# A change to a kernel

A Trainium2 kernel in raw Bass. Each change is traced through the code before it is run; then its result is given, and at the end why.

## The inputs

From the reference program:

~~~python
D_MODEL = 1024
BATCH = 1
SEQ = 256
DEPTH = 2
N_MIXERS = 4
EPS = 1e-6
Q_BLOCK = 128
CHUNK = 128
MLA_HEADS = 8
MLA_NOPE = 128
MLA_ROPE = 64
MLA_V = 128
MLA_Q_LORA = 384
MLA_KV_LORA = 256
ROPE_THETA = 10000.0
DIFF_HEADS = 8
DIFF_HD = D_MODEL // (2 * DIFF_HEADS)
MLSTM_HEADS = 8
MLSTM_QK = D_MODEL // 2 // MLSTM_HEADS
MLSTM_V = D_MODEL // MLSTM_HEADS
RET_HEADS = D_MODEL // 256
RET_QK = 256
RET_V = 2 * D_MODEL // RET_HEADS
FFN_HIDDEN = 2816
CONV_W = 3
DEPTH_2 = 1
HEAD_DIM = 64
MOBA_HEADS = 8
MOBA_BLOCK = 256
MOBA_TOPK = 3
DSA_HEADS = 8
DSA_MAX_TOPK = 256
IDX_HEADS = 8
IDX_DIM = 64
N_GROUPS = 4
EXPERTS_PER_GROUP = 8
N_EXPERTS = N_GROUPS * EXPERTS_PER_GROUP
EXPERT_TOPK = 2
EXPERT_FF = 512
DISPATCH_BLOCK = 256
Q_CHUNK = 128
RMS_EPS = 1e-6
NEG = -1e30
MOBA_WIDTH = MOBA_HEADS * HEAD_DIM
DSA_WIDTH = DSA_HEADS * HEAD_DIM
IDX_SCALE = (IDX_HEADS * IDX_DIM) ** -0.5
IN_COLS = sum(IN_SIZES)
SPLIT_POINTS = tuple(int(v) for v in np.cumsum(IN_SIZES)[:-1])
def setup_inputs(seed=0):
    out = dict(first_inputs(seed))
    for name, value in second_inputs(seed + 1).items():
        if name != "x":
            out[name + "_2"] = value
    return out
def setup_inputs(seed=0):
    import zlib
    import numpy as np
    out = dict(_drawn_inputs(seed))
    spreads = {}
    factors = {'ffn_conv_b': 3.262,
     'diff_subln_g': 3.859,
     'g_mix_2': 4.96,
     'g_ffn_2': 4.033,
     'b_group_2': 8.0,
     'b_expert_2': 8.0,
     'g_final_2': 2.836}
    for name, (base, spread) in spreads.items():
        noise = np.random.default_rng([zlib.crc32(name.encode()), seed]).standard_normal(out[name].shape)
        drawn = base * np.exp(spread * noise) if base else spread * noise
        out[name] = __import__('jax').numpy.asarray(drawn.astype(out[name].dtype))
    for name, factor in factors.items():
        out[name] = (out[name] * factor).astype(out[name].dtype)
    return out
~~~

## The kernel

This version passes the check below. Parts that the changes do not touch are left out, as marked.

~~~python
from contextlib import ExitStack
import numpy as np
import concourse.bass as bass
from concourse import mybir
F32 = mybir.dt.float32
F32R = mybir.dt.float32r
I32 = mybir.dt.int32
ALU = mybir.AluOpType
ACT = mybir.ActivationFunctionType
AX = mybir.AxisListType.X
P = 128
S = 256
NT = S // P
D = 1024
KT = D // P
# ... lines 16 to 31 left out
CAP = 64
ROUNDS = S // CAP
# ... lines 34 to 38 left out
HALF = 2048
SLOTS = 8
TURN_PAIRS = 4
# ... lines 42 to 68 left out
def plan():
    G, A, BANK, TURN = {}, {}, [], []
# ... lines 71 to 113 left out
    def mla_beside(s):
# ... lines 115 to 117 left out
        elif s == 2:
            groups("mla_kv1", 4, [7, 4, 5, 6])
        elif s == 3:
            groups("mla_qrt3", 1, [7])
        elif s == 4:
            groups("par", 3, [4, 5, 6])
        elif s == 6:
# ... lines 125 to 130 left out
    def diff_beside(s):
# ... lines 132 to 135 left out
        elif s in (1, 3, 5):
            groups(f"diff_q{s}", 1, [6])
        elif s == 7:
# ... lines 139 to 168 left out
def build(nc, A, cst, out):
    G, A_, BANK, TURNS, W = plan()
    ctx = ExitStack()
    with ctx:
        def sb(name, shape, dt=F32):
            return ctx.enter_context(nc.sbuf_tensor(name, shape, dt))
        def sem(name):
            return ctx.enter_context(nc.semaphore(name))
# ... lines 177 to 180 left out
        ring = sb("ring", [P, 3 * RING, HALF])
# ... lines 182 to 185 left out
        gpre, gpost = sb("gpre", [P, D]), sb("gpost", [P, D])
# ... lines 187 to 189 left out
        h = sb("h", [P, NT, D])
        xn = sb("xn", [P, NT, D])
        with nc.sbuf_tensor("xh", [P, KT, S], F32R) as xh, nc.sbuf_tensor("xl", [P, KT, S], F32R) as xl:
            pass
        xspare = sb("xspare", [P, 2 * HALF])
# ... lines 195 to 201 left out
        def r3(ap, **k):
            return ap.rearrange("p (a b) -> p a b", **k)
        qT, kT = r3(view(0, 2048), b=S), r3(view(2048, 2048), b=S)
        vtok = r3(view(4096, 2048), b=D)
        otok = r3(view(6144, 2048), b=D)
        sc_sb = view(8192, 2048).rearrange("p (c j t k) -> p c j t k", c=2, j=2, t=NT)
        rt = r3(view(8192, 1024), b=512)
        qrT = r3(view(9216, 1024), b=S)
        rr = r3(view(10240, 1024), b=512)
        pT = view(10240, 1024).rearrange("p (c k q) -> p c k q", c=2, k=NT)
        krT = view(11264, 256)
        mla_rr = r3(view(6144, 1024), b=512)
        scratch = view(11520, 128)
        pr_sb = xn[:, :, :].rearrange("p a (b c) -> p (a b) c", c=NT * S)
        def prob(hd, j, maps, t, k0=0, n=S):
            return pr_sb[:, (maps * hd + j) % 4, t * S + k0:t * S + k0 + n]
        def duo(x, j, t, k0=0, n=S):
            i = (2 * x + j) % 6
            at = S * t + k0
            return pr_sb[:, i, at:at + n] if i < 4 else gpost[:, 512 * (i - 4) + at:512 * (i - 4) + at + n]
        cqn, ckvn = r3(view(0, 2 * QL), b=QL), r3(view(2048, NT * KVL), b=KVL)
        krr = r3(view(4096, NT * P), b=P)
        cq, ckv = (xh[:, 0:3], xl[:, 0:3]), (xh[:, 3:5], xl[:, 3:5])
        qaT, kaT = r3(view(0, 1024), b=S), r3(view(1024, 1024), b=S)
        qbT, kbT = r3(view(2048, 1024), b=S), r3(view(3072, 1024), b=S)
        va, vb = r3(view(6144, 1024), b=512), r3(view(7168, 1024), b=512)
        qiT, kiT = qrT, krT
        score = sb("score", [P, NT, S])
        selm = r3(prow[:, 0:4, :].rearrange("p a b -> p (a b)"), b=S)
        work = [score[:, :, :], selm]
        tanh_of = [view(4096, 2048), view(0, 2048)]
        diag = r3(view(7168, NT * P), b=P)
        scale_row = lamp[:, :, :].rearrange("p a b -> p (a b)")
        fbuf = [[view((3 * b + x) * S, S) for x in range(3)] for b in range(4)]
        cpar = view(24 * S, 64).rearrange("p (a b c) -> p a b c", a=4, b=2)
        XgT = r3(view(0, KT * P), b=P)
        hid = view(1024, EF)
        silu = view(1536, EF)
        hidT = r3(view(2048, EF), b=P)
        Sel = view(2560, NT * 2 * CAP).rearrange("p (t e c) -> p t e c", t=NT, e=2)
        selT = sb("selT", [P, 2, NT, P], F32R)
        yh, yl = (y[:, :, :].rearrange("p a b -> p (a b)") for y in (hh, hl))
        gate, posm, mask = (r3(view(10240 + 64 * n, NT * NE), b=NE) for n in range(3))
        lg = r3(view(10432, NT * 36), b=36)
        rb = view(10504, 512)
        gpair = r3(view(11016, NT * 2), b=2)
        gslot = view(11020, 1)
        xT = r3(view(4096, 2048), b=S)
        flag = sb("flag", [P, 1], I32)
        wi, top8 = sb("wi", [P, NT, 8]), sb("top8", [P, NT, 8])
        ss_o, rs_o = sb("ss_o", [P, 16]), sb("rs_o", [P, 16])
        w4, g_top, g_first = rb[:, 0:4], rb[:, 4:6], rb[:, 6:8]
        r_minus, r_sums, r_scale = rb[:, 8:12], rb[:, 12:16], rb[:, 16:18]
        top_of, two_of = r3(rb[:, 32:48], b=8), r3(rb[:, 48:64], b=8)
        g_hot, g_not, g_exp = (r3(rb[:, 64 + 8 * n:72 + 8 * n], b=NG) for n in range(3))
        e_of, e_left, e_exp = (r3(rb[:, 128 + 64 * n:192 + 64 * n], b=NE) for n in range(3))
        bank_full = [sem(f"bank_full{b}") for b in range(8)]
        bank_moved = [sem(f"bank_moved{b}") for b in range(8)]
        arrived, second_half = [sem(f"arrived{c}") for c in range(SLOTS)], sem("second_half")
        slots_used = sem("slots_used")
        piece_here = [sem(f"piece_here{b}") for b in range(RING)]
        high_ready, low_ready, pieces_used = sem("high_ready"), sem("low_ready"), sem("pieces_used")
        x_high = sem("x_high")
        gpre_here, gpost_here = sem("gpre_here"), sem("gpost_here")
        s_const, s_tables, s_rows, s_x, s_gains, s_mla = (
            sem(n) for n in ("s_const", "s_tables", "s_rows", "s_x", "s_gains", "s_mla"))
        vec = sem("vec")
        h_ready, h_squares = sem("h_ready"), sem("h_squares")
        eps_set, sums_ready, guessed = sem("eps_set"), sem("sums_ready"), sem("guessed")
        xn_ready, scales_ready = sem("xn_ready"), sem("scales_ready")
        down_squares = sem("down_squares")
        post_squares = sem("post_squares")
        neg_max, exped, probs = sem("neg_max"), sem("exped"), sem("probs")
        pair_squares, logged = sem("pair_squares"), sem("logged")
        o_ready, scored, diag_ready = sem("o_ready"), sem("scored"), sem("diag_ready")
        rectified, gate_scaled = sem("rectified"), sem("gate_scaled")
        lam_dots, lam_exps = sem("lam_dots"), sem("lam_exps")
        up_full, centre, conv_done = sem("up_full"), sem("centre"), sem("conv_done")
        conv_step, g_squared, g_inner, tanhed, g_half, hid_high, hid_ready = (
            sem(n) for n in ("conv_step", "g_squared", "g_inner", "tanhed", "g_half", "hid_high", "hid_ready"))
        params_set, ffn_full = sem("params_set"), sem("ffn_full")
        rows_scaled, row_scale, maxima, logits_exp, mask_ready, flag_ready = (
            sem(n) for n in ("rows_scaled", "row_scale", "maxima", "logits_exp", "mask_ready", "flag_ready"))
        sel_ready, xg_full, xg_ready, h1_full, h3_full, silu_ready, hidden_ready = (
            sem(n) for n in ("sel_ready", "xg_full", "xg_ready", "h1_full", "h3_full", "silu_ready", "hidden_ready"))
        hidT_full, hidT_ready, selT_full, selT_ready, y_full, y_high, y_low, pos_step, moe_full = (
            sem(n) for n in ("hidT_full", "hidT_ready", "selT_full", "selT_ready", "y_full", "y_high", "y_low",
                             "pos_step", "moe_full"))
        last_added, last_squares, last_sums, gained = (
            sem(n) for n in ("last_added", "last_squares", "last_sums", "gained"))
        out_ready, stored = [sem(f"out_ready{t}") for t in range(NT)], sem("stored")
        def full(eng, g):
# ... lines 294 to 298 left out
        slots = [view(6144, 2 * HALF)]
        slots += [pairs_of[tail[2 * x] // 2] for x in range(RING // 2)]
        slots += [pairs_of[RING // 2 + b] for b in tail]
        slots += [xspare[:, :]]
        def slot_of(j, x, e):
            return (6 * j + 2 * x + e) % SLOTS, (6 * j + 2 * x + e) // SLOTS
        def rows_of(j, x, e, k, n):
            return slots[slot_of(j, x, e)[0]][:, n * k:n * k + n]
        def parts(p, k, n):
            return [x[:, p % PARTS, 0:k * n].rearrange("p (k n) -> p k n", k=k) for x in (high, low)]
        def have(eng, j, x, four):
            for e in range(2):
                c, turn = slot_of(j, x, e)
                eng.wait_ge(arrived[c], 48 * four + (16 * turn + 16))
        ident = cs[:, C_ID:C_ID + P]
        caus = r3(cs[:, C_CAUS:C_CAUS + NT * S], b=S)
        dist = r3(cs[:, C_DIST:C_DIST + NT * S], b=S)
        cos = r3(cs[:, C_COS:C_COS + NT * HD], b=HD)
        sin = r3(cs[:, C_SIN:C_SIN + NT * HD], b=HD)
# ... lines 318 to 323 left out
        HALVES = [(t, q) for q in range(2) for t in range(NT)]
        block = ctx.enter_context(nc.Block())
        @block.sync
        def _(sp):
            def load(p, moves, turn=0):
                if p >= RING:
                    sp.wait_ge(low_ready, p - RING + 1 + TURN * turn)
                for dst, src in moves:
                    sp.dma_start(dst, src).then_inc(piece_here[p % RING], 16)
# ... lines 333 to 340 left out
            def rows_on(dst, src):
                sp.dma_start(dst, src.rearrange("(r m) -> r m", m=P)).then_inc(s_rows, 16)
            def pre_gains(n, src):
                if n:
                    sp.wait_ge(xn_ready, 4 * n)
                sp.dma_start(gpre[:, :], src.partition_broadcast(P)).then_inc(gpre_here, 16)
            def post_gains(n, src):
                if n:
                    sp.wait_ge(h_ready, 2 * n)
                for g in range(G["mla_down"], G["mla_down"] + 4) if n == 0 else ():
                    moved(sp, g)
                sp.dma_start(gpost[:, :], src.partition_broadcast(P)).then_inc(gpost_here, 16)
            for t in range(NT):
                sp.dma_start(h[:, t, :], A["x"][0, t * P:t * P + P, :]).then_inc(s_x, 16)
            sp.dma_start(cs[:, C_ID:C_ID + P], cst[:, C_ID:C_ID + P]).then_inc(s_const, 16)
# ... lines 356 to 359 left out
            sp.dma_start(cs[:, P:], cst[:, P:]).then_inc(s_tables, 16)
            sp.dma_start(gpost[:, 0:QL], A["mla_q_norm_g"][0].partition_broadcast(P)).then_inc(s_mla, 16)
            sp.dma_start(gpost[:, QL:QL + KVL], A["mla_kv_norm_g"][0].partition_broadcast(P)).then_inc(s_mla, 16)
# ... lines 363 to 373 left out
            sp.dma_start(lamp[:, :, :].rearrange("p a b -> p (a b)"),
                         A["diff_lambda"][0].rearrange("a b -> (a b)").partition_broadcast(P)).then_inc(s_gains, 16)
            sp.dma_start(br[:, 0:NG], A["b_group_2"][0].partition_broadcast(P)).then_inc(s_gains, 16)
            sp.dma_start(br[:, NG:], A["b_expert_2"][0].partition_broadcast(P)).then_inc(s_gains, 16)
            sp.dma_start(wr[:, :, 0:NG], A["w_group_2"][0].rearrange("(p k) n -> p k n", p=P)).then_inc(s_gains, 16)
            sp.dma_start(wr[:, :, NG:], A["w_expert_2"][0].rearrange("(p k) n -> p k n", p=P)).then_inc(s_gains, 16)
            def square(p, w):
                weights(p, w, [(k, 2, 0, D) for k in range(0, w.shape[0] // P, 2)])
            def ffn_up(p, l, j, turn=0):
                w = A["ffn_w_up"][l].rearrange("(k p) (a n) -> p k a n", p=P, a=2)
                d = raw[:, p % RING, :].rearrange("p (k a n) -> p k a n", a=2, n=P)
                load(p, [(d[:, :, a], w[:, :, a, bass.ds(j * P, P)]) for a in range(2)], turn)
            def ffn_down(p, l, m, turn=0):
                w = A["ffn_w_down"][l].rearrange("(k p) n -> p k n", p=P)
                d = raw[:, p % RING, :].rearrange("p (k n) -> p k n", n=D)
                load(p, [(d[:, x:x + 1], w[:, bass.ds(2 * m + x, 1)]) for x in range(2)], turn)
            def ffn(l, behind):
# ... lines 391 to 398 left out
                with sp.Fori(0, 2) as i:
# ... lines 400 to 409 left out
            for x, name in enumerate(QKV):
# ... lines 411 to 420 left out
            def behind1():
                pre_gains(4, A["g_mix_2"][0])
                post_gains(3, A["norm_g"][1, 3])
            ffn(1, behind1)
            w_in = A["w_in_2"][0]
            weights(W["qi"], w_in, [(0, 3, 3072, 584), (3, 3, 3072, 584), (6, 2, 3072, 584)])
            for name, at in [("qa", 0), ("ka", 512), ("va", 1024), ("qb", 1536), ("kb", 2048), ("vb", 2560)]:
                weights(W[name], w_in[:, at:at + 512], two)
            pre_gains(5, A["g_ffn_2"][0])
            for n in range(8):
                weights(W["gates"] + n, w_in, [(0, KT, 3656 + 256 * n, 256)])
            for x in "ab":
                weights(W["p" + x], A[f"w_proj_{x}_2"][0], [(0, 4, 512 * n, 512) for n in range(2)])
            square(W["wout"], A["w_out_2"][0])
            full(sp, A_["hyb_att"][1][5, 1])
            post_gains(4, A["g_final_2"])
            def vacated(c):
                if c == 0:
                    full(sp, A_["hyb_att"][2][7])
                elif c < 3:
                    sp.wait_ge(low_ready, W["end"] - RING + 2 * c)
                else:
                    sp.wait_ge(pieces_used, W["end"] - RING + min(c - 3, RING - 1) + 1)
            def four_pairs(i, four, begins=False, ends=False):
                for j in range(TURN_PAIRS):
                    for x, name in enumerate(["w1_2", "w3_2", "w2_2"]):
                        w = A[name][0].rearrange("e (p k) n -> p e (k n)", p=P)
                        for e in range(2):
                            c, turn = slot_of(j, x, e)
                            if begins and turn == 0:
# ... lines 451 to 465 stand in the diff
            four_pairs(NP // TURN_PAIRS - 1, NP // TURN_PAIRS - 1, ends=True)
            sp.wait_ge(flag_ready, 1)
            over = sp.value_load(flag[0:1, 0:1], min_val=0, max_val=1)
            with sp.If(over):
                with sp.Fori(1, ROUNDS) as r:
                    with sp.Fori(0, NP // TURN_PAIRS) as i:
                        four_pairs(i, r * (NP // TURN_PAIRS) + i)
            for n in range(2):
                for t in range(NT):
                    sp.wait_ge(out_ready[t], n + 1)
                    sp.dma_start(out[0, t * P:t * P + P, 512 * n:512 * n + 512],
                                 xn[:, t, 512 * n:512 * n + 512]).then_inc(stored, 16)
            sp.wait_ge(stored, 32 * NT)
        @block.gpsimd
        def _(pool):
            def lows(p, n=PIECE, turn=0):
                pool.wait_ge(high_ready, p + 1 + TURN * turn)
                pool.tensor_tensor(low[:, p % PARTS, 0:n], raw[:, p % RING, 0:n], high[:, p % PARTS, 0:n],
                                   ALU.subtract).then_inc(low_ready, 1)
            p = 0
            for l in range(2):
                while p < W[f"ffn{l}"] + 8:
                    lows(p, WIDTH[p])
                    p += 1
                with pool.Fori(0, 2) as i:
                    for x in range(TURN):
                        lows(p + x, turn=i)
                p += 2 * TURN
# ... lines 494 to 499 stand in the diff
            def behind(ins):
                if owed[0]:
                    ins.then_inc(pieces_used, owed[0])
                owed[0] = 0
            def begin(g):
                if TURNS[g]:
                    pe.wait_ge(bank_moved[BANK[g]], TURNS[g])
                return bank[BANK[g]]
            def end(ins, g):
                ins.then_inc(bank_full[BANK[g]], 1)
            def product(out_, a, b, start, stop):
                first = pe.matmul(out_, a[0], b[0], start=start, stop=False)
                pe.matmul(out_, a[0], b[1], start=False, stop=False)
                return first, pe.matmul(out_, a[1], b[0], start=False, stop=stop)
            def transposes(g, blocks):
                b = begin(g)
                at = 0
                for n, src in enumerate(blocks):
                    rows, cols = src.shape[0], src.shape[1]
                    ins = pe.transpose(b[0:cols, at:at + rows], src, ident[0:rows, 0:rows])
                    if n == 0 and len(blocks) > 1:
                        behind(ins)
                    at += rows
                end(ins, g)
            def x_transposed(name, site):
                for q in range(2):
                    for t in range(NT):
                        pe.wait_ge(xn_ready, 4 * site + 2 * q + t + 1)
                        transposes(G[name] + 2 * q + t, [xn[:, t, P * k:P * k + P] for k in range(4 * q, 4 * q + 4)])
                for t in range(NT):
# ... lines 530 to 540 left out
            def by_token(g0, p0, x, k_counts, widths, order=None, k_from=0, k_all=None, x_from=0):
                cols = [(c, t) for c in range(len(widths)) for t in range(NT)]
                group = {ct: g0 + (order(*ct) if order else n) for n, ct in enumerate(cols)}
                k_all = k_all or sum(k_counts)
                k0 = k_from
                for n, ks in enumerate(k_counts):
# ... lines 547 to 565 left out
            def by_feature(g, ws, x, kt):
                b = begin(g)
                for n, w in enumerate(ws):
# ... lines 569 to 687 left out
            def mla_beside(s):
# ... lines 689 to 691 left out
                elif s == 2:
                    keys_values(1, W["up"] + 5)
                elif s == 3:
                    rotated_queries(3)
                elif s == 4:
# ... lines 697 to 700 left out
                elif s in (6, 8, 10):
# ... lines 702 to 713 left out
            def ffn(l):
# ... lines 715 to 727 left out
                def down(p, j, n, turn=0, start=False, stop=False):
                    pe.wait_ge(low_ready, p + 1 + TURN * turn)
                    w = parts(p, 2, D)
                    for x in range(2):
                        pe.wait_ge(hid_ready, n + (n0 + 1 + x))
                        for t in range(NT):
                            for hf in range(2):
                                first, ins = product(bank[4 + 2 * t + hf][:, :],
                                                     [y[:, (j + x) % 4, t * P:t * P + P] for y in (hh, hl)],
                                                     [y[:, x, 512 * hf:512 * hf + 512] for y in w],
# ... lines 738 to 769 left out
            def diff_beside(s):
# ... lines 771 to 774 left out
                elif s in (1, 3, 5):
                    two_heads(G[f"diff_q{s}"], W["qkv"] + 5 + s)
                elif s in (7, 9):
# ... lines 778 to 927 left out
            for t in range(NT):
                for q in range(2):
                    pe.wait_ge(xn_ready, 4 * 5 + 2 * t + q + 1)
                    transposes((G["x5b"] if t else G["x5"]) + q, [xn[:, t, P * k:P * k + P] for k in range(4 * q, 4 * q + 4)])
# ... lines 932 to 948 left out
            def gather(n, first=0, last=KT, frees=0):
                if first == 0:
                    pe.wait_ge(sel_ready, 1 + n)
                for k in range(first, last):
                    for t in range(NT):
                        ins = pe.matmul(bank[2 + k // 4][:, P * (k % 4):P * (k % 4) + P],
                                        xn[:, t, P * k:P * k + P], Sel[:, t].rearrange("p e c -> p (e c)"),
# ... lines 956 to 960 left out
                    if k % 4 == 3:
                        ins.then_inc(xg_full, 1)
            def select_transposed(n):
                pe.wait_ge(xg_ready, 2 + 2 * n)
                for e in range(2):
                    for t in range(NT):
                        ins = pe.matmul(bank[3][CAP * e:CAP * e + CAP, 0:2], Sel[:, t, e, :], gpair[:, t, :],
                                        start=t == 0, stop=t == NT - 1)
                        if e == 0 and t == 0:
                            ins.then_inc(slots_used, 1)
                for t in range(NT):
                    ins = pe.transpose(bank[3][:, P * (1 + t):P * (2 + t)], Sel[:, t].rearrange("p e c -> p (e c)"), ident)
                ins.then_inc(selT_full, 1)
            def scatter(n, hf, odd, start=False, stop=False):
                pe.wait_ge(y_high, 1 + hf + 2 * n)
                pe.wait_ge(y_low, 1 + hf + 2 * n)
                for t in range(NT):
                    for x, y in enumerate((yh, yl)):
                        ins = pe.matmul(bank[4 + 2 * t + hf][:, :], selT[:, odd, t, :], y[:, 512 * hf:512 * hf + 512],
                                        start=start and x == 0, stop=stop and x == 1)
                    if stop:
                        ins.then_inc(moe_full, 1)
            def pair(n, j, four, first=False, opens=False, last=False, start=False, by_halves=False):
                pe.wait_ge(xg_ready, 1 + 2 * n)
                for x, done in enumerate((h1_full, h3_full)):
                    if x and not opens:
                        for hf in range(2):
                            scatter(n - 1, hf, (j - 1) % 2, start=start)
                    for k in range(KT):
                        if k == 4 and x == 0:
# ... lines 991 to 996 stand in the diff
                            if k == 0 and e == 0 and x == 0 and not first:
                                ins.then_inc(slots_used, 1)
                    ins.then_inc(done, 1)
                    if x == 0:
                        select_transposed(n)
                if not last:
                    gather(n + 1, 0, 6, frees=1)
                pe.wait_ge(hidden_ready, 1 + n)
                for k in range(4):
                    ins = pe.transpose(bank[0][:, P * k:P * k + P], hid[:, P * k:P * k + P], ident)
                    if k == 0 and last:
                        ins.then_inc(slots_used, 1)
                ins.then_inc(hidT_full, 1)
                if not last:
# ... lines 1011 to 1028 stand in the diff
            def one_round(base, fours, first=False, behind=None):
                gather(base)
                for j in range(TURN_PAIRS):
                    pair(base + j, j, fours, first=first and j == 0, opens=j == 0, start=j == 1)
                with pe.Fori(1, NP // TURN_PAIRS - 1) as i:
                    for j in range(TURN_PAIRS):
                        pair(base + TURN_PAIRS * i + j, j, fours + i)
                over = behind() if behind else None
                for j in range(TURN_PAIRS):
                    i = NP // TURN_PAIRS - 1
                    pair(base + (TURN_PAIRS * i + j), j, fours + i, last=j == TURN_PAIRS - 1,
                         by_halves=first and j == TURN_PAIRS - 1)
                return over
            def overflow():
                pe.wait_ge(flag_ready, 1)
                return pe.value_load(flag[0:1, 0:1], min_val=0, max_val=1)
            over = one_round(0, 0, first=True, behind=overflow)
            with pe.If(over):
                with pe.Fori(1, ROUNDS) as r:
                    pe.wait_ge(last_added, 4 * r)
                    one_round(r * NP, r * (NP // TURN_PAIRS))
        @block.scalar
        def _(act):
            ready = [0]
            def high_of(p, n=PIECE, turn=0):
                act.wait_ge(piece_here[p % RING], 32 * (p // RING + 1) + 32 * (TURN // RING) * turn)
                if p >= PARTS:
                    act.wait_ge(pieces_used, p - PARTS + 1 + TURN * turn)
                act.activation(high[:, p % PARTS, 0:n], raw[:, p % RING, 0:n], ACT.Copy).then_inc(high_ready, 1)
            def split(last):
                while ready[0] <= min(last, W["end"] - 1):
                    high_of(ready[0], WIDTH[ready[0]])
                    ready[0] += 1
            def squares(dst, src, junk, done, scale=1.0):
                act.activation(junk, src, ACT.Square, scale=scale, accum_out=dst).then_inc(done, 1)
            def h_sums(site, dst=16, junk=None):
                for t in range(NT):
# ... lines 1066 to 1069 left out
                    squares(st[:, t:t + 1], h[:, t, :], xn[:, t, :] if junk is None else view(junk + D * t, D), h_squares)
                act.wait_ge(h_squares, 2 * site + 2)
                guess(st[:, dst:dst + 2], st[:, 0:2], D)
            def guess(dst, sums, width):
                act.activation(dst, sums, ACT.Abs_reciprocal_sqrt, bias=eps_t[:, 0:1],
# ... lines 1075 to 1079 left out
            def copy(g, dst, src, func=ACT.Copy, scale=1.0):
                full(act, g)
                act.activation(dst, src, func, scale=scale).then_inc(bank_moved[BANK[g]], 1)
            def high_part(g, dst, src, scale=1.0):
                full(act, g)
                act.activation(dst, src, ACT.Copy, scale=scale).then_inc(x_high, 1)
            def high_tiles(name, order, n, first=0, scale=1.0):
                for x, (t, q) in enumerate(order):
# ... lines 1088 to 1090 left out
            def tiles(g, dst, t, n, scale=1.0):
                copy(g, dst[:, 0:n, t * P:t * P + P], bank[BANK[g]][:, 0:n * P].rearrange("p (a b) -> p a b", b=P), scale=scale)
            def out_sums(banks):
                for n, (b, wait) in enumerate(banks):
# ... lines 1095 to 1099 left out
                guess(st[:, 16:18], st[:, 18:20], D)
# ... lines 1101 to 1106 left out
            def attention(name, biased, output, between=None):
                heads, maps = STAGES[name]
                sc, tr, ou = A_[name]
                for s in range(heads + 3):
# ... lines 1111 to 1116 left out
                    if s < heads:
                        act.wait_ge(neg_max, heads_done[0] + s + 1)
                        for j in range(maps):
                            for t in range(NT):
# ... lines 1121 to 1127 left out
                                elif t == NT - 1:
# ... lines 1129 to 1142 left out
            high_tiles("x0", HALVES, 4)
# ... lines 1144 to 1180 left out
            def mla_beside(s):
                if s < 3:
                    split(W["up"] + s + 6)
                elif s in (6, 8, 10):
# ... lines 1185 to 1188 left out
                elif s == 2:
                    keys_values(1)
                elif s == 3:
# ... lines 1192 to 1228 left out
            high_tiles("x1", HALVES, 4)
# ... lines 1230 to 1233 left out
            high_tiles("x2", HALVES, 4)
# ... lines 1235 to 1245 left out
            def diff_beside(s):
# ... lines 1247 to 1251 left out
                elif s in (2, 6):
# ... lines 1253 to 1274 left out
            high_tiles("x3", HALVES, 4)
# ... lines 1276 to 1278 left out
            high_tiles("x4", HALVES, 4)
# ... lines 1280 to 1289 left out
            for name, behind, dst in [("qa", "ka", qaT), ("index", "ka", None), ("va", "va", va), ("ka", "va", kaT),
# ... lines 1291 to 1296 left out
                for t in range(0 if name == "index" else NT):
                    if name[0] == "v":
                        g = G[name] + t
                        copy(g, dst[:, t, :], bank[BANK[g]][:, :], scale=st[:, 28 + t:29 + t])
                    else:
                        tiles(G[name + "_t"] + t, dst, t, 4, HD_SCALE if name == "ka" else 1.0)
# ... lines 1303 to 1342 left out
            for t in range(NT):
                act.wait_ge(h_ready, 2 * 4 + t + 1)
                squares(st[:, t:t + 1], h[:, t, :], view(2048 + D * t, D), h_squares)
                if t:
                    act.wait_ge(h_squares, 2 * 5 + 2)
                    guess(st[:, 16:18], st[:, 0:2], D)
# ... lines 1349 to 1352 left out
            for t in range(NT):
                act.activation(xn[:, t, :], xn[:, t, :], ACT.Copy, scale=st[:, 16 + t:17 + t]).then_inc(rows_scaled, 1)
# ... lines 1355 to 1361 left out
            def pair(n):
# ... lines 1363 to 1366 left out
                for hf in range(2):
                    act.wait_ge(y_full, 2 * n + (1 + hf))
                    act.activation(yh[:, 512 * hf:512 * hf + 512], bank[1 + hf][:, :], ACT.Copy).then_inc(y_high, 1)
            act.wait_ge(flag_ready, 1)
            over = act.value_load(flag[0:1, 0:1], min_val=0, max_val=1)
            with act.Fori(0, NP) as i:
                pair(i)
            with act.If(over):
                with act.Fori(NP, ROUNDS * NP) as n:
                    pair(n)
                act.wait_ge(last_added, 4 * ROUNDS)
            load_table(ACT.Abs_reciprocal_sqrt)
            for n, (t, hf) in enumerate(HALVES):
                act.wait_ge(last_added, n + 1)
                squares(st[:, 2 + 2 * t + hf:3 + 2 * t + hf], h[:, t, 512 * hf:512 * hf + 512],
                        view(512 * n, 512), last_squares)
            act.wait_ge(last_sums, 1)
            guess(st[:, 16:18], st[:, 18:20], D)
            act.wait_ge(gained, 5)
            for hf in range(2):
                x = xn[:, 1, 512 * hf:512 * hf + 512]
                act.activation(x, x, ACT.Copy, scale=st[:, 17:18]).then_inc(out_ready[1], 1)
        @block.vector
        def _(dve):
# ... lines 1391 to 1395 left out
            def refined(dst, src, width=D, n=2):
                v2, a = ([st[:, at + x:at + x + 1] for x in range(n)] for at in (32, 48))
                y = [dst[:, x:x + 1] for x in range(n)]
                for x in range(n):
                    ins = dve.tensor_scalar(v2[x], src[:, x:x + 1], -0.5 / width, -0.5 * EPS, ALU.mult, ALU.add)
# ... lines 1401 to 1410 left out
            def spread(ap, *shape):
                return ap.unsqueeze(len(ap.shape)).to_broadcast([P, *shape])
# ... lines 1413 to 1415 left out
            def low_part(g, low_, high_, src, scale=None):
                x_parts[0] += 1
                dve.wait_ge(x_high, x_parts[0])
                if scale is None:
                    ins = dve.tensor_tensor(low_, src, high_, ALU.subtract)
                else:
                    ins = dve.scalar_tensor_tensor(low_, src, scale, high_, ALU.mult, ALU.subtract)
                ins.then_inc(bank_moved[BANK[g]], 1)
            def low_tiles(name, order, n, first=0, scale=None):
                for i, (t, q) in enumerate(order):
# ... lines 1426 to 1428 left out
            def normed(site, by_rows=False):
# ... lines 1430 to 1432 left out
                for t, q in HALVES:
                    x = slice(512 * q, 512 * q + 512)
                    if by_rows:
                        dst = blocks(xn[:, t, x], 4)
                        src, g = (y.rearrange("p (d k) -> p k d", k=KT)[:, 4 * q:4 * q + 4, :] for y in (h[:, t, :], gpre[:, :]))
                    else:
                        dst, src, g = xn[:, t, x], h[:, t, x], gpre[:, x]
                    dve.scalar_tensor_tensor(dst, src, st[:, 16 + t:17 + t], g, ALU.mult, ALU.mult).then_inc(xn_ready, 1)
            def x_transposed(name, site):
                normed(site)
                low_tiles(name, HALVES, 4)
            def x_gained(name, site):
                dve.wait_ge(gpre_here, 16 * (site + 1))
                for t, q in HALVES:
                    dve.wait_ge(*((h_ready, 2 * (site - 1) + t + 1) if site else (s_x, 32)))
                    x = slice(512 * q, 512 * q + 512)
                    dve.tensor_tensor(xn[:, t, x], h[:, t, x], gpre[:, x], ALU.mult).then_inc(xn_ready, 1)
                low_tiles(name, HALVES, 4)
# ... lines 1451 to 1453 left out
            def post(site, banks, ring_groups):
                dve.wait_ge(gpost_here, 16 * (site + 1))
                for n, b in enumerate(banks):
                    t, hf = divmod(n, 2)
                    dve.wait_ge(post_squares, 4 * site + n + 1)
                    ins = dve.tensor_tensor(xn[:, t, 512 * hf:512 * hf + 512], bank[b][:, :],
                                            gpost[:, 512 * hf:512 * hf + 512], ALU.mult)
# ... lines 1461 to 1469 left out
                for t in range(NT):
                    dve.scalar_tensor_tensor(h[:, t, :], xn[:, t, :], st[:, 16 + t:17 + t], h[:, t, :],
# ... lines 1472 to 1477 left out
            def rope(g, t, nh, moves, off=0):
# ... lines 1479 to 1481 left out
                src = x.rearrange("p (h two d) -> p h two d", two=2, d=32)
                t2 = swapped[:, 0:nh * HD].rearrange("p (h two d) -> p h two d", two=2, d=32)
                cb = cos[:, t, :].unsqueeze(1).to_broadcast([P, nh, HD])
                scale = st[:, 28 + t:29 + t]
                xr = x.rearrange("p (h d) -> p h d", d=HD)
                for y in range(2):
                    sb_ = sin[:, t, 32 * y:32 * y + 32].unsqueeze(1).to_broadcast([P, nh, 32])
                    ins = dve.scalar_tensor_tensor(t2[:, :, y, :], src[:, :, 1 - y, :], scale, sb_, ALU.mult, ALU.mult)
                link(ins)
                link(dve.scalar_tensor_tensor(xr, xr, scale, cb, ALU.mult, ALU.mult))
                for dst, hd, n in moves:
                    a, b = (y[:, HD * hd:HD * (hd + n)] for y in (x, swapped))
                    if n == 1:
                        a, b = (y.unsqueeze(1).to_broadcast([P, 2, HD]) for y in (a, b))
                    ins = dve.tensor_tensor(dst, a, b, ALU.add)
                ins.then_inc(bank_moved[BANK[g]], 1)
            exps_done = [0]
            def attention(name, bias=None, output=None, beside=None):
                heads, maps = STAGES[name]
                sc, tr, ou = A_[name]
                for s in range(heads + 4):
                    if s < heads:
                        c = s % 2
                        for j in range(maps):
                            g = sc[s, j]
                            full(dve, g)
                            src = bank[BANK[g]][:, :].rearrange("p (t k) -> p t k", t=NT)
                            if bias:
                                ap, factor = bias(s)
                                ins = dve.scalar_tensor_tensor(sc_sb[:, c, j], ap, factor, src, ALU.mult, ALU.subtract)
# ... lines 1512 to 1516 left out
                                src = sc_sb[:, c, j]
                            ins = dve.tensor_reduce(att[:, 1, c, j, :], src, AX, ALU.min)
# ... lines 1519 to 1556 left out
            for t in range(NT):
                dve.scalar_tensor_tensor(cqn[:, t, :], bank[BANK[g + t]][:, 0:QL], st[:, 20 + t:21 + t],
                                         gpost[:, 0:QL], ALU.mult, ALU.mult).then_inc(bank_moved[BANK[g + t]], 1)
# ... lines 1560 to 1562 left out
            for t in range(NT):
                dve.scalar_tensor_tensor(ckvn[:, t, :], bank[BANK[g + 2 + t]][:, 0:KVL], st[:, 22 + t:23 + t],
                                         gpost[:, QL:QL + KVL], ALU.mult, ALU.mult)
# ... lines 1566 to 1573 left out
            def rotated_queries(n):
# ... lines 1575 to 1578 left out
                src = bank[BANK[g]][:, 0:2 * P]
                c = cos.unsqueeze(2).to_broadcast([P, NT, 2, HD])
                for y in range(2):
                    s_ = sin[:, :, 32 * y:32 * y + 32].unsqueeze(2).to_broadcast([P, NT, 2, 32])
                    d, x = (z.rearrange("p (t h two d) -> p t h two d", t=NT, h=2, two=2) for z in (r1, src))
                    ins = dve.tensor_tensor(d[:, :, :, y, :], x[:, :, :, 1 - y, :], s_, ALU.mult)
                link(ins)
                x = src.rearrange("p (t h d) -> p t h d", t=NT, h=2)
                link(dve.tensor_tensor(x, x, c, ALU.mult))
                dve.tensor_tensor(mla_rr[:, :, P * n:P * n + P], r3(src, b=P), r3(r1, b=P),
# ... lines 1589 to 1591 left out
            def mla_beside(s):
                if s in (0, 1):
                    rotated_queries(s + 2)
                elif s == 4:
# ... lines 1596 to 1628 left out
            def ffn(l):
                for j in range(6):
                    tile(l * FT + j, j % 4, lambda w, a: convT[:, l, w, a, j:j + 1])
                with dve.Fori(0, 2) as i:
                    dve.tensor_copy(cpar[:, :, :, :], convT[:, l, :, :, bass.ds(8 * i + 6, 8)]).then_inc(params_set, 1)
# ... lines 1634 to 1649 left out
            def outputs_scaled(m):
# ... lines 1651 to 1655 left out
                dve.tensor_tensor(otok[:, :, S * m:S * m + S].rearrange("p t (j d) -> p j t d", d=P),
                                  bank[BANK[g]][:, :].rearrange("p (j t d) -> p j t d", j=2, t=NT),
                                  spread(r3(r, b=NT), 2, NT, P), ALU.mult).then_inc(bank_moved[BANK[g]], 1)
# ... lines 1659 to 1664 left out
            def diff_beside(s):
                if s in (5, 7, 9, 11):
                    outputs_scaled((s - 5) // 2)
                elif s in (6, 8, 10):
# ... lines 1669 to 1742 left out
            for s in range(duos + 4):
# ... lines 1744 to 1757 left out
                for n in GATES.get(s - 1, []):
# ... lines 1759 to 1761 left out
                    dve.tensor_tensor(x, x, scale_row.unsqueeze(1).to_broadcast([P, 2, S]), ALU.mult).then_inc(gate_scaled, 1)
# ... lines 1763 to 1788 left out
            for t in range(NT):
                for hf in range(2):
                    g = G["hyb_o"] + 2 * t + hf
                    full(dve, g)
                    x = h[:, t, 512 * hf:512 * hf + 512]
# ... lines 1794 to 1798 left out
                for q in range(2):
                    src, gain = (y.rearrange("p (d k) -> p k d", k=KT)[:, 4 * q:4 * q + 4, :] for y in (h[:, t, :], gpre[:, :]))
                    dve.tensor_tensor(blocks(xn[:, t, 512 * q:512 * q + 512], 4), src, gain, ALU.mult).then_inc(xn_ready, 1)
# ... lines 1802 to 1818 left out
            for t in range(NT):
                ins = dve.scalar_tensor_tensor(e_of[:, t, :].rearrange("p (g e) -> p g e", g=NG),
                                               g_not[:, t, :].unsqueeze(2).to_broadcast([P, NG, EPG]), NEG,
# ... lines 1822 to 1841 left out
            dve.tensor_scalar(flag[:, :], st[:, 25:26], CAP + 0.5, None, ALU.is_gt).then_inc(flag_ready, 1)
            iota = cs[:, C_IOTA:C_IOTA + CAP].unsqueeze(1).to_broadcast([P, 2, CAP])
            def select(n, i, gates=True):
                if gates:
                    dve.tensor_copy(gpair, gate[:, :, bass.ds(2 * i, 2)])
                for t in range(NT):
                    ins = dve.tensor_tensor(Sel[:, t], iota, posm[:, t, bass.ds(2 * i, 2)].unsqueeze(2).to_broadcast(
# ... lines 1849 to 1854 left out
            def pair(n, i, odd, last=False):
# ... lines 1856 to 1869 left out
                for hf in range(2):
                    dve.wait_ge(y_high, 1 + hf + 2 * n)
                    dve.tensor_tensor(yl[:, 512 * hf:512 * hf + 512], bank[1 + hf][:, :],
                                      yh[:, 512 * hf:512 * hf + 512], ALU.subtract).then_inc(y_low, 1)
            def added(n0):
                for n, (t, hf) in enumerate(HALVES):
                    dve.wait_ge(moe_full, n0 + (n + 1))
                    x = h[:, t, 512 * hf:512 * hf + 512]
                    dve.tensor_tensor(x, x, bank[4 + 2 * t + hf][:, :], ALU.add).then_inc(last_added, 1)
            def one_round(base):
                with dve.Fori(0, NP // 2 - 1) as i:
                    for odd in range(2):
                        pair(base + 2 * i + odd, 2 * i + odd, odd)
                pair(base + (NP - 2), NP - 2, 0)
                pair(base + (NP - 1), NP - 1, 1, last=True)
            select(0, 0, gates=False)
            dve.wait_ge(logits_exp, 4)
            link(dve.tensor_tensor(e_exp, e_exp, mask, ALU.mult))
            link(dve.tensor_reduce(r_scale, e_exp, AX, ALU.add))
            link(dve.tensor_tensor(r_scale, r_scale, r_sums[:, 0:2], ALU.mult))
            link(dve.reciprocal(r_scale, r_scale))
            for t in range(NT):
                ins = dve.tensor_scalar(gate[:, t, :], e_exp[:, t, :], r_scale[:, t:t + 1], None, ALU.mult)
            link(ins)
            link(dve.tensor_copy(gpair, gate[:, :, 0:2]))
            take(0)
            dve.wait_ge(flag_ready, 1)
            over = dve.value_load(flag[0:1, 0:1], min_val=0, max_val=1)
            one_round(0)
            added(0)
            with dve.If(over):
                with dve.Fori(1, ROUNDS) as r:
                    dve.tensor_scalar(posm, posm, -float(CAP), None, ALU.add).then_inc(pos_step, 1)
                    dve.wait_ge(pos_step, r)
                    dve.wait_ge(last_added, 4 * r)
                    select(r * NP, 0)
                    take(r * NP)
# ... lines 1907 to 1917 stand in the diff
            dve.wait_ge(last_sums, 1)
            refined(st[:, 16:18], st[:, 18:20])
            dve.wait_ge(gained, 4)
            dve.tensor_copy(st[:, 26:27], st[:, 17:18]).then_inc(gained, 1)
            for hf in range(2):
                x = xn[:, 0, 512 * hf:512 * hf + 512]
                dve.tensor_scalar(x, x, st[:, 16:17], None, ALU.mult).then_inc(out_ready[0], 1)
_INS = ["x", "norm_g", "ffn_w_up", "ffn_conv_w", "ffn_conv_b", "ffn_w_down", "mla_w_dq", "mla_q_norm_g", "mla_w_uq",
        "mla_w_dkv", "mla_kv_norm_g", "mla_w_ukv", "mla_w_o", "diff_w_qkv", "diff_lambda", "diff_subln_g", "diff_w_o",
        "g_mix_2", "w_in_2", "w_proj_a_2", "w_proj_b_2", "w_out_2", "g_ffn_2", "w_group_2", "b_group_2", "w_expert_2",
        "b_expert_2", "w1_2", "w3_2", "w2_2", "g_final_2"]
def kernel(**inputs):
    import concourse.bacc as _bacc
    from concourse.bass_utils import run_bass_kernel_spmd as _run
    nc = _bacc.Bacc("TRN2", target_bir_lowering=False, num_devices=1)
    arrays, aps = {}, {}
    for name in _INS:
        a = np.ascontiguousarray(inputs[name])
        arrays[f"in_{name}"] = a
        aps[name] = nc.dram_tensor(f"in_{name}", a.shape, mybir.dt.from_np(a.dtype), kind="ExternalInput").ap()
    arrays["constants"] = constants()
    cst = nc.dram_tensor("constants", (P, C_END), F32, kind="ExternalInput").ap()
    out = nc.dram_tensor("out", (1, S, D), F32, kind="ExternalOutput").ap()
    build(nc, aps, cst, out)
    r = _run(nc, [arrays], core_ids=[0])
    return r.results[0]["out"]
~~~

## The check

Each version is built for the chip and then run in the instruction-level simulator with its race detector on. The run must end, and the outputs must be finite and agree with the reference within bounds. A version can fail by a data race, a semaphore race, a deadlock, NaN or inf, wrong values, a read of memory that it has not written, or a refusal by the build. The simulator fills memory that was never written with NaN and refuses most reads of bytes that still belong to an earlier tile.

## Change 1, to the kernel above

~~~diff
--- before.py
+++ after.py
@@ -451,15 +451,23 @@
                                 vacated(c)
                             elif e == 0:
                                 sp.wait_ge(slots_used, 12 * four + (3 * j + x - SLOTS // 2 + 1))
-                            if ends and j == TURN_PAIRS - 1 and x == 2:
+                            if ends and j == TURN_PAIRS - 1:
                                 continue
                             sp.dma_start(slots[c].unsqueeze(1), w[:, bass.ds(8 * i + (2 * j + e), 1), :]).then_inc(arrived[c], 16)
-                if ends:
-                    for a, done in enumerate((arrived, [second_half] * SLOTS)):
-                        for e in range(2):
-                            c = slot_of(j, 2, e)[0]
-                            sp.dma_start(slots[c][:, a * HALF:a * HALF + HALF].unsqueeze(1),
-                                         w[:, bass.ds(8 * i + (2 * j + e), 1), a * HALF:a * HALF + HALF]).then_inc(done[c], 16)
+                        if ends and j == TURN_PAIRS - 1:
+                            halves_of(name, j, x, 8 * i + 2 * j)
+            def halves_of(name, j, x, expert):
+                for a, done in enumerate((arrived, [second_half] * SLOTS)):
+                    for e in range(2):
+                        c = slot_of(j, x, e)[0]
+                        w = A[name][0, expert + e]
+                        if x < 2:
+                            n = slice(a * HALF, a * HALF + HALF)
+                            dst, src = slots[c][:, n], w.rearrange("(p k) n -> p (k n)", p=P)[:, n]
+                        else:
+                            n = slice(512 * a, 512 * a + 512)
+                            dst, src = r3(slots[c], b=D)[:, :, n], w.rearrange("(p k) n -> p k n", p=P)[:, :, n]
+                        sp.dma_start(dst, src).then_inc(done[c], 16)
             four_pairs(0, 0, begins=True)
             with sp.Fori(1, NP // TURN_PAIRS - 1) as i:
                 four_pairs(i, i)
@@ -494,6 +502,15 @@
             while p < W["end"]:
                 lows(p, WIDTH[p])
                 p += 1
+            pool.wait_ge(flag_ready, 1)
+            over = pool.value_load(flag[0:1, 0:1], min_val=0, max_val=1)
+            with pool.If(over):
+                pool.wait_ge(last_added, 4 * ROUNDS)
+            pool.wait_ge(gpost_here, 5 * 16)
+            for n, (t, hf) in enumerate(HALVES):
+                pool.wait_ge(last_added, n + 1)
+                pool.tensor_tensor(xn[:, t, 512 * hf:512 * hf + 512], h[:, t, 512 * hf:512 * hf + 512],
+                                   gpost[:, 512 * hf:512 * hf + 512], ALU.mult).then_inc(gained, 1)
         @block.tensor
         def _(pe):
             owed = [0]
@@ -991,6 +1008,8 @@
                             pe.wait_ge(xg_ready, 2 + 2 * n)
                         if k == 0:
                             have(pe, j, x, four)
+                        elif k == 4 and by_halves:
+                            pe.wait_ge(second_half, 32 * (x + 1))
                         for e in range(2):
                             ins = pe.matmul(bank[x][CAP * e:CAP * e + CAP, :], XgT[:, k, CAP * e:CAP * e + CAP],
                                             rows_of(j, x, e, k, EF), start=k == 0, stop=k == KT - 1)
@@ -1011,18 +1030,16 @@
                     gather(n + 1, 6, KT)
                     pe.wait_ge(xg_ready, 3 + 2 * n)
                 pe.wait_ge(hidT_ready, 1 + n)
-                for k in range(4):
-                    if k == 0:
-                        have(pe, j, 2, four)
-                    elif k == 2 and by_halves:
-                        pe.wait_ge(second_half, 32)
-                    for hf in range(2):
+                have(pe, j, 2, four)
+                for hf in range(2):
+                    if hf and by_halves:
+                        pe.wait_ge(second_half, 96)
+                    for k in range(4):
                         for e in range(2):
                             ins = pe.matmul(bank[1 + hf][CAP * e:CAP * e + CAP, :], hidT[:, k, CAP * e:CAP * e + CAP],
                                             rows_of(j, 2, e, k, D)[:, 512 * hf:512 * hf + 512],
                                             start=k == 0, stop=k == 3)
-                        if k == 3:
-                            ins.then_inc(y_full, 1)
+                    ins.then_inc(y_full, 1)
                 if last:
                     for hf in range(2):
                         scatter(n, hf, j % 2, stop=True)
@@ -1907,11 +1924,6 @@
                     one_round(r * NP)
                     added(4 * r)
                     dve.wait_ge(last_added, 4 * r + 4)
-            dve.wait_ge(gpost_here, 5 * 16)
-            dve.wait_ge(last_added, 4)
-            for n, (t, hf) in enumerate(HALVES):
-                dve.tensor_tensor(xn[:, t, 512 * hf:512 * hf + 512], h[:, t, 512 * hf:512 * hf + 512],
-                                  gpost[:, 512 * hf:512 * hf + 512], ALU.mult).then_inc(gained, 1)
             sums = st[:, 2:6].rearrange("p (t h) -> p t h", h=2)
             dve.wait_ge(last_squares, 4)
             dve.tensor_tensor(st[:, 18:20], sums[:, :, 0], sums[:, :, 1], ALU.add).then_inc(last_sums, 1)
~~~

### Trace

1. The diff, hunk by hunk.
 - Sync, last call `four_pairs(..., ends=True)`: for j = 3 all of w1, w3 and w2 now load by halves through `halves_of`. It touches `slots[c]`, `arrived[c]` and `second_half`.
 - Gpsimd: a flag read, an `If(over)`, a wait on `gpost_here`, and four products h*gpost into xn, with `last_added` waits and `gained` increments.
 - Tensor, up products: `second_half` waits for 32*(x+1) at k = 4.
 - Tensor, down products: hf becomes the outer loop, k the inner, with a wait for 96 before hf = 1. It touches banks 1 and 2 and `y_full`.
 - Vector: the four products and the waits on `gpost_here` and `last_added` 4 are gone.

2. Shapes and indices of the new loads. NP is 16 pairs (32 experts, two at a time) and TURN_PAIRS is 4, so the last call has i = 3 and four = 3. The experts are `8 * i + 2 * j` = 30, plus e, so 30 and 31, within 32. w1 and w3 are 1024 x 512, viewed as [128, 4096] and cut at 2048. rows_of(j, x, e, k, EF) takes columns 512k to 512k+512, so k 0..3 is the first half and k = 4 starts the second. w2 is 512 x 1024, seen as [128, 4, 1024] and cut at column 512. `r3(slots[c], b=D)` is [128, 4, 1024] as well. Halves and their readers agree. Each inner run is 2 KiB or 8 KiB. The helper is defined before the first call runs. Closed by those counts.

3. Slots and their release. `slot_of(3, x, e)` is (18 + 2x + e) % 8: slots 2, 3 for w1, 4, 5 for w3, 6, 7 for w2, with turns 2. The waits are `12 * four + (3 * j + x - SLOTS // 2 + 1)` = 42, 43, 44. On the tensor queue the increments at pair m are 3m at its first w1 matmul, 3m+1 at the first matmul of `select_transposed(n)`, and one more tied to `gather(n + 1, 0, 6, frees=1)`, whose line is left out; the formula of three per pair fits 3m+2. Slots 2, 3 last held j = 1, x = 2 (pair 13), free at 42, the first matmul of pair 14. The other two are freed by pair 14's w1 and w3, at 43 and 44. The wait stands at e == 0, before `halves_of` is called at the end of that x, so overwriting is guarded.

4. `arrived[c]` for j = 3. The ordinary load is skipped by `continue`, and `halves_of` adds 16 for a = 0 only. `have` waits for 48*3 + 16*2 + 16 = 192. Each of slots 2 to 7 gets three loads per four, one per turn, so 12 loads by the end give 192. Each load of one slot follows the use of the previous, so no two of them share the count in flight. Closed by `.then_inc(done[c], 16)` with done = arrived for a = 0.

5. `second_half`. Who increments it? For x = 0 two DMAs (slots 2, 3) give 32; for x = 1 two more (slots 4, 5) give 64; for x = 2 two more (slots 6, 7) give 96. Previously only the x = 2 pair existed, and the one wait was for the full 32. The new waits are `pe.wait_ge(second_half, 32 * (x + 1))`, so 32 and 64, then `pe.wait_ge(second_half, 96)`.
   Question: can a DMA of x = 1 or x = 2 supply part of the 32 that x = 0 is meant to supply?
   Between the x = 0 issue and the x = 1 issue, sync waits only for slots_used 43, and before x = 2 only for 44. Both come from pair 14's matmuls on the tensor queue. The wait for second_half 32 stands in pair 15, after `have(pe, 3, 0, 3)` and the k = 0..3 matmuls of pair 15. So nothing in the issue of x = 1 or x = 2 depends on that wait having been passed, nor on any completion of x = 0's second halves. All six second-half DMAs can be in flight when the tensor queue stands at 32.
   Each DMA adds its 16 in parts, one per SDMA engine as that engine's share lands. The Trainium skill's DMA page says that completion is not FIFO per issuing engine, and that two in-flight DMAs sharing a semaphore let a wait pass before the first has fully landed. A count of 32 may thus be 14 + 12 from slots 2, 3 and 6 from slot 4.

6. Could `arrived` close it? `have(pe, j, 0, four)` waits for the a = 0 DMAs of slots 2 and 3, issued before the a = 1 ones of the same x. It says nothing of the a = 1 DMAs. For x = 1, `have` on slots 4 and 5 follows only their first halves, again issued after x = 0's second halves, but that `have` stands after the wait for 32. The strongly ordered increment covers earlier writes of its own SDMA engine only. The wait at 32, and likewise the one at 64 (where x = 2's increments can join), can be met by different increments. The wait at 96 takes all six in full and is sound. The finding stands, on sync's `done[c]` increments against the tensor wait. The bytes behind it, columns 2048..4095 of slots 2 and 3, are then read by the k = 4..7 matmuls without an order, a data race that follows from the same wait.

7. Down products. Per hf, k runs 0..3 and e 0..1; bank 1 + hf, partitions 0..63 for e = 0 and 64..127 for e = 1. The two open groups lie in different quadrants, so `start` of one does not clear the other. `ins` after the loops is k = 3, e = 1, and TensorE matmuls complete in program order, so `y_full` rises once per hf, as `act.wait_ge(y_full, 2 * n + (1 + hf))` expects. Scalar reads bank 1 while bank 2 is written, in different banks. Bank 2's earlier gather is behind `xg_ready` 3 + 2n when not last. No fault.

8. Gpsimd products. Operands are fp32 in SBUF, none in PSUM. flag is written by the vector engine with `flag_ready` before the load. With over set, pool waits for last_added 16, otherwise for 1..4; h's halves are final in either case, since `added(0)` gives exactly 4 when no further round runs. Is xn still read by the tensor engine's gathers? `last_added` follows `moe_full`, which the last scatter signals after every gather on an in-order queue. gpost's fifth load is behind `gpost_here` 80. Scalar's squares only read h, and write a view at 0..2047 and their sums in `st`, apart from xn.

9. Removed vector block. Its wait for last_added 4 went with it; the next use is `dve.wait_ge(last_squares, 4)`, and scalar's squares each waited for `last_added`. The scaling of xn waits for `gained` 4, now pool's four, and scalar for 5, whose fifth comes from the vector copy after 4. Gpsimd's `gained` increments are on its own completions, and 4 is its whole count before that copy. Nothing waits on a partial value. No cycle: pool needs only `last_added` and `gpost_here`.

10. Weighing. The only fault found is the shared `second_half` at 32 and 64. It follows from program structure on every schedule: unordered DMA increments meet a partial wait. The unordered read of the second halves of w1 and w3 lies behind it, and the values could still come out right on a lucky schedule. The wait is met before the read, so the forecast is that the detector stops at the semaphore race.

Verdict before the run: it fails with a semaphore race (chance of passing: 6 in 100).

### Result

The version failed with a semaphore race.

~~~text
SemaphoreRace: PE (I-7689) waits for semaphore $124 second_half >= 32, which can be met by SP (I-968) (incremented it to 16), SP (I-969) (incremented it to 32) and also by SP (I-978) (incremented it to 80), SP (I-979) (incremented it to 96): on hardware the wait may pass after either.
~~~

## Trying a fix

Steps 5 and 6 found it: the PE wait `second_half >= 32` is meant for I-968 and I-969, the second halves of slots 2 and 3, but I-978 and I-979, x = 2's DMAs to 80 and 96, can also meet it. Each x needs its own count, which keeps the early loads.

~~~diff
--- before.py
+++ after.py
@@ -258,5 +258,5 @@
         bank_full = [sem(f"bank_full{b}") for b in range(8)]
         bank_moved = [sem(f"bank_moved{b}") for b in range(8)]
-        arrived, second_half = [sem(f"arrived{c}") for c in range(SLOTS)], sem("second_half")
+        arrived, second_half = [sem(f"arrived{c}") for c in range(SLOTS)], [sem(f"second_half{x}") for x in range(3)]
         slots_used = sem("slots_used")
         piece_here = [sem(f"piece_here{b}") for b in range(RING)]
@@ -458,5 +458,5 @@
                             halves_of(name, j, x, 8 * i + 2 * j)
             def halves_of(name, j, x, expert):
-                for a, done in enumerate((arrived, [second_half] * SLOTS)):
+                for a, done in enumerate((arrived, [second_half[x]] * SLOTS)):
                     for e in range(2):
                         c = slot_of(j, x, e)[0]
@@ -1010,5 +1010,5 @@
                             have(pe, j, x, four)
                         elif k == 4 and by_halves:
-                            pe.wait_ge(second_half, 32 * (x + 1))
+                            pe.wait_ge(second_half[x], 32)
                         for e in range(2):
                             ins = pe.matmul(bank[x][CAP * e:CAP * e + CAP, :], XgT[:, k, CAP * e:CAP * e + CAP],
@@ -1034,5 +1034,5 @@
                 for hf in range(2):
                     if hf and by_halves:
-                        pe.wait_ge(second_half, 96)
+                        pe.wait_ge(second_half[2], 32)
                     for k in range(4):
                         for e in range(2):
~~~

Each of the three semaphores receives exactly two DMAs of 16, and its one wait asks for all 32, so no other increment can stand in. The tensor queue still waits for w1, w3 and w2 before their second halves. Two more semaphores are taken; the message's $124 suggests room below 256, though left-out lines could take more. The main risk is a second fault in the gpsimd products or the down loop that the first stop hid, but recounting their waits shows none. Chance of passing: 88 in 100.

The patched version passed the check.

The run confirms that the patched version passes the check; it was not run on a chip. The patch cures the fault: one semaphore per x leaves each wait with the full 32 of its own two DMAs, and adds no wait. All of the change is kept, at the price of two more semaphores. The wait for w3 at `k == 4` was mended with the one reported; neither was tested alone.

## Why change 1 failed

The Trainium skill's DMA page decides it: the SDMA engines that carry a DMA post their increments independently, so with two DMAs in flight on one semaphore a wait can pass before the first has fully landed. Before the change only w2's two second halves raised `second_half`, and its one wait asked for their full total of 32. A chip could therefore multiply stale w1 columns (not run).

The trace in hindsight. The forecast was right, by the real cause. Step 5 decided it: nothing orders w3's or w2's issue after the wait for 32. One remark in step 9 is false: pool needs more than `last_added` and `gpost_here`, since it first waits for `flag_ready`. The vector engine raises that before its pair rounds, so the finding of no cycle stands. Of the deciding steps, 4, 5 and 6 hold on a recount: `arrived` 48*3 + 32 + 16 = 192, `second_half` 32, 64, 96. Step 3 rested on the left-out `frees=1` line for the increment 3m+2, and step 2's sixteen pairs on a left-out definition of NP. The patched version keeps the down-product order and the gpsimd products, and its pass bears out those parts of steps 7 to 9 for the simulator. The wait at 64, named in step 6, has the same fault by the code; the message names only 32.

To carry over. When a change adds DMAs to a semaphore that used to be waited on only at its full total, check each new partial wait: unless the later DMAs are issued only after that wait has passed, or only after the DMAs that it counts have completed, give each group its own semaphore or make the wait ask for the full total.
